# A change to a kernel

A Trainium2 kernel in Tile. Each change is traced through the code before it is run; then its result is given, and at the end why.

## The inputs

From the reference program:

~~~python
D_MODEL = 1024
BATCH = 1
SEQ = 512
DEPTH = 2
EPS = 1e-6
SSD_HEAD_DIM = 64
SSD_INNER = D_MODEL
SSD_HEADS = SSD_INNER // SSD_HEAD_DIM
SSD_GROUPS = 2
SSD_STATE = 128
SSD_CONV = 4
SSD_CHUNK = 128
SSD_XBC = SSD_INNER + 2 * SSD_GROUPS * SSD_STATE
MLA_HEADS = D_MODEL // 128
MLA_NOPE = 128
MLA_ROPE = 64
MLA_V = 128
MLA_Q_LORA = D_MODEL // 2
MLA_KV_LORA = D_MODEL // 4
MLA_QBLOCK = 128
ROPE_THETA = 10000.0
GDN_HEAD_K = 128
GDN_HEAD_V = 128
GDN_V_HEADS = D_MODEL // GDN_HEAD_V
GDN_QK_HEADS = GDN_V_HEADS // 2
GDN_CONV = 4
GDN_CHUNK = 64
GDN_QK = GDN_QK_HEADS * GDN_HEAD_K
GDN_VW = GDN_V_HEADS * GDN_HEAD_V
GDN_QKV = 2 * GDN_QK + GDN_VW
N_BRANCH = 3
D_FF = 4 * D_MODEL
IN_SIZES = (SSD_INNER, SSD_XBC, SSD_HEADS, MLA_Q_LORA, MLA_KV_LORA, MLA_ROPE,
            GDN_QKV, GDN_VW, GDN_V_HEADS, GDN_V_HEADS, N_BRANCH * D_MODEL)
kernel_name = 'hybrid_ssd_mla_gdn_parallel_block'
~~~

The reference program's inputs, by name, type and shape:

~~~text
x: float32 [1, 512, 1024]
positions: int32 [1, 512]
norm1_g: float32 [2, 1024]
w_in: float32 [2, 1024, 9568]
ssd_conv_w: float32 [2, 4, 1536]
ssd_conv_b: float32 [2, 1536]
ssd_dt_bias: float32 [2, 16]
ssd_a_log: float32 [2, 16]
ssd_d: float32 [2, 16]
ssd_norm_g: float32 [2, 1024]
mla_q_norm_g: float32 [2, 512]
mla_w_uq: float32 [2, 512, 1536]
mla_kv_norm_g: float32 [2, 256]
mla_w_ukv: float32 [2, 256, 2048]
gdn_conv_w: float32 [2, 4, 2048]
gdn_dt_bias: float32 [2, 8]
gdn_a_log: float32 [2, 8]
gdn_norm_g: float32 [2, 128]
w_ssd_out: float32 [2, 1024, 1024]
w_mla_out: float32 [2, 1024, 1024]
w_gdn_out: float32 [2, 1024, 1024]
w_out: float32 [2, 1024, 1024]
norm2_g: float32 [2, 1024]
w_up: float32 [2, 1024, 4096]
w_down: float32 [2, 4096, 1024]
final_norm_g: float32 [1024]
~~~

## The kernel

This version passes the check below. Parts that the changes do not touch are left out, as marked.

~~~python
import itertools
from contextlib import ExitStack, contextmanager
import numpy as np
import concourse.bass as bass
import concourse.tile as tile
from concourse import mybir
from concourse._compat import with_exitstack
F32 = mybir.dt.float32
F32R = mybir.dt.float32r
BF16 = mybir.dt.bfloat16
I32 = mybir.dt.int32
AF = mybir.ActivationFunctionType
ALU = mybir.AluOpType
AX = mybir.AxisListType
PSUM = bass.MemoryType.PSUM
DRAM = bass.MemoryType.DRAM
P = 128
S = 512
T = S // P
D = 1024
KD = D // P
EPS = 1e-6
O_SZ, O_XBC, O_DT, O_CQ, O_CKV, O_KR = 0, 1024, 2560, 2576, 3088, 3344
O_GQ, O_GK, O_GV, O_GZ, O_GB, O_GA, O_GATE = 3408, 3920, 4432, 5456, 6480, 6488, 6496
NBLK = 6
HALVES = (slice(0, S // 2), slice(S // 2, S))
PARAMS = ('gdn_conv_w', 'ssd_conv_w', 'ssd_conv_b', 'norm1_g', 'ssd_norm_g', 'mla_q_norm_g', 'mla_kv_norm_g',
          'gdn_norm_g', 'norm2_g')
ROWS = ('ssd_dt_bias', 'gdn_dt_bias', 'ssd_a_log', 'gdn_a_log', 'ssd_d')
# ... lines 30 to 44 left out
    inv = 10000.0 ** (-(np.arange(0, 64, 2).astype(np.float64)) / 64.0)
# ... lines 46 to 50 left out
def hybrid_kernel(ctx, tc, a, out, depth=2, taps=None):
# ... lines 52 to 54 left out
    def mk(pl, shape, dt, tag, bufs=None):
        return pl.tile(shape, dt, tag=tag, name=f"{tag}_{next(uid)}", bufs=bufs)
    def tap(name, ap):
        if taps and name in taps:
            sync.dma_start(taps[name], ap)
    def f32(ap):
        return ap.bitcast(F32)
    def bc_mid(ap, n):
        sh = list(ap.shape)
        return ap.unsqueeze(1).to_broadcast([sh[0], n] + sh[1:])
    def bc_last(ap, n):
        sh = list(ap.shape)
        return ap.unsqueeze(len(sh)).to_broadcast(sh + [n])
    cst = ctx.enter_context(tc.tile_pool(name="cst", bufs=1))
    sp = ctx.enter_context(tc.tile_pool(name="sp", bufs=1))
    wp = ctx.enter_context(tc.tile_pool(name="wp", bufs=4))
    lp = ctx.enter_context(tc.tile_pool(name="lp", bufs=1))
    ps_acc = ctx.enter_context(tc.tile_pool(name="ps_acc", bufs=4, space=PSUM))
    ps_sm = ctx.enter_context(tc.tile_pool(name="ps_sm", bufs=3, space=PSUM))
    dr = ctx.enter_context(tc.tile_pool(name="dr", bufs=1, space=DRAM))
    def acc_bank():
        return mk(ps_acc, [P, 512], F32, "acc")
    def y_bank():
        return mk(ps_sm, [P, 512], F32, "yt", 1)
    def sm_bank():
        return mk(ps_sm, [P, 512], F32, "sm")
    cm = a["cmats"]
    ct = mk(cst, [P, NBLK * P + 80], F32, "ct")
    def blk(i):
        return ct[:, i * P : (i + 1) * P]
# ... lines 85 to 95 left out
    def load_constants():
        sync.dma_start(ct[:, P : NBLK * P], cm[:, P : NBLK * P])
        sync.dma_start(inv_c, cm[:, (NBLK + 2) * P : (NBLK + 2) * P + 2])
        dve.tensor_copy(id_b, ident)
# ... lines 100 to 125 left out
    def split_half(raw, hold=None):
        n = raw.shape[1]
        hi, lo = hold or (mk(wp, [P, n], F32R, "whi"), mk(wp, [P, n], F32R, "wlo"))
        with tc.high_priority():
            act.copy(hi, raw)
            dve.tensor_tensor(lo, raw, f32(hi), ALU.subtract)
        return hi, lo
    def weights(w2d, c0, n, K, hold=None):
        kt = min(1024 // n, K // P)
        step = 512 // n
        for k0 in range(0, K // P, kt):
            raw = mk(wp, [P, kt * n], F32, "wraw", 2)
            sync.dma_start(raw.rearrange("p (k n) -> p k n", n=n),
                           w2d[k0 * P : (k0 + kt) * P, c0 : c0 + n].rearrange("(k p) n -> p k n", p=P))
            for q in range(0, kt, step):
                hi, lo = split_half(raw[:, q * n : (q + step) * n], hold and hold[k0 + q])
                v = lambda x: x.rearrange("p (k n) -> p k n", n=n)
                yield k0 + q, v(hi), v(lo)
    def mm3(o, ah, al, bh, bl, start, stop, more=False):
        pe.matmul(o, ah, bh, start=start, stop=False, skip_group_check=more)
        pe.matmul(o, ah, bl, start=False, stop=False, skip_group_check=more)
        pe.matmul(o, al, bh, start=False, stop=stop, skip_group_check=more)
    def dense_F(gen, cols, K, xh, xl, mid=None, banks=None):
        pss = banks or [acc_bank() for _ in cols]
        last = K // P - 1
        if mid:
            gen = list(gen)
            for i, hf in enumerate(HALVES):
                for ps, c in zip(pss, cols):
                    for k0, wh, wl in gen:
                        for k in range(wh.shape[1]):
                            kk = k0 + k
                            mm3(ps[:, hf], wh[:, k, c], wl[:, k, c], xh[kk][:, hf], xl[kk][:, hf], kk == 0, kk == last)
                if i == 0:
                    mid()
            return pss
        for k0, wh, wl in gen:
            for ps, c in zip(pss, cols):
                for k in range(wh.shape[1]):
                    a_, b_ = wh[:, k, c], wl[:, k, c]
                    mm3(ps[: a_.shape[1], :], a_, b_, xh[k0 + k], xl[k0 + k], k0 + k == 0, k0 + k == last)
        return pss
    def tiles(n):
        return [slice(i, i + P) for i in range(0, n, P)]
    def dense_T(gen, n, K, xh, xl, evac, cols=lambda w: w, mid=None, hook=None):
        pss = [acc_bank()[:, :n] for _ in range(T)]
        last = K // P - 1
        def part(w, ts):
            k0, wh, wl = w
            for t in ts:
                tok = slice(t * P, (t + 1) * P)
                for k in range(wh.shape[1]):
                    kk = k0 + k
                    mm3(pss[t], xh[kk][:, tok], xl[kk][:, tok], cols(wh[:, k, :]), cols(wl[:, k, :]), kk == 0, kk == last)
        if hook:
            gen = list(gen)
            for t in range(T):
                for w in gen:
                    part(w, (t,))
                evac(t, pss[t])
                hook(t)
            return
        if mid:
            lead = [next(gen) for _ in range(4)]
            for w in lead:
                part(w, (0, 1))
            mid()
            for w in lead:
                part(w, (2, 3))
        for w in gen:
            part(w, range(T))
        for t in range(T):
            evac(t, pss[t])
    def split_act(hi, lo, src):
        with tc.high_priority(30):
            act.copy(hi, src)
            dve.tensor_tensor(lo, src, f32(hi), ALU.subtract)
    def split_gain(hi, lo, ps, g):
        act.activation(hi, ps, AF.Copy, scale=g)
        dve.scalar_tensor_tensor(lo, ps, g, f32(hi), ALU.mult, ALU.subtract)
    def rsq(o, ss, scale, eps, exp=None):
        dve.tensor_scalar(o, ss, scale, eps, ALU.mult, ALU.add)
        pool.tensor_tensor(o, o, (exp if exp is not None else nhalf)[:, : o.shape[1]], ALU.pow)
    def silu2(o, x):
        act.activation(o, x, AF.Tanh, scale=0.5)
        dve.scalar_tensor_tensor(o, o, 1.0, x, ALU.add, ALU.mult)
    def hilo_tags(pl, base, n=KD, w=S):
        return ([mk(pl, [P, w], F32R, f"{base}h{k}") for k in range(n)],
                [mk(pl, [P, w], F32R, f"{base}l{k}") for k in range(n)])
    def square(o, x, pl, tag, bufs=2):
        jk = mk(pl, [P, 512], F32, tag, bufs)
        act.activation(jk, x, AF.Square, accum_out=o)
    def row_scale(ss):
        rs = mk(sp, [P, 1], F32, "nrs", 4)
        dve.tensor_tensor(rs, ss[:, 0:1], ss[:, 1:2], ALU.add)
        rsq(rs, rs, 1.0 / D, EPS)
        return rs
    def norm_half(i, xs, ssq, gcol, pl, hs, ls, tag="xr", bufs=4):
        xr = []
        for t in (2 * i, 2 * i + 1):
# ... lines 226 to 235 left out
    def load_params(ly):
        pc = mk(sp, [P, 155], F32, "pc", 2)
        prow = mk(sp, [P, 64], F32, "prow", 2)
        if ly == 0:
            act.dma_start(pc, a["pcols"][ly])
        else:
            sync.dma_start(pc, a["pcols"][ly])
            sync.dma_start(prow, a["prows"][ly].partition_broadcast(P))
        return pc, prow
    h_pool = ExitStack()
    hpl = h_pool.enter_context(tc.tile_pool(name="hp", bufs=1, reuse_waits="tile"))
# ... lines 247 to 249 left out
    def in_order(start):
        last = {}
        for i in nc.cur_bb.bb.instructions[start:]:
            if i.engine in last:
                tc.add_manual_dep(i, last[i.engine], mybir.DependencyInfo(mybir.DependencyClass.NoSync, mybir.DependencyReason.DATA),
                                  reason="in_order")
            last[i.engine] = i.name
        return [next(i for i in reversed(nc.cur_bb.bb.instructions) if i.engine == e.engine) for e in (act, dve)]
# ... lines 258 to 262 left out
    def spin(n):
        for i in range(n):
            pe.matmul(ps_warm, warm[:, :P], warm, start=True, stop=True)
# ... lines 266 to 273 left out
    def load_x(t):
        for i in range(2):
            hf = slice(i * 512, (i + 1) * 512)
            sync.dma_start(xt[:, t, hf], xsrc[t * P : (t + 1) * P, hf])
    def load_w(i):
        sync.dma_start(raws[i].rearrange("p (k n) -> p k n", n=512),
                       a["w_in"][0][2 * i * P : (2 * i + 2) * P, O_CQ : O_CQ + 512].rearrange("(k p) n -> p k n", p=P))
    def squares(t):
        for i in range(2):
            square(ssq[t][:, i : i + 1], xt[:, t, i * 512 : (i + 1) * 512], hpl, "hj")
        rs[t] = row_scale(ssq[t])
    def scale(t):
        xr[t] = mk(hpl, [P, D], F32, "xr", 4)
        dve.tensor_scalar(xr[t], xt[:, t], rs[t], None, ALU.mult)
    def split_w(*ks):
        for k in ks:
            hi, lo = split_half(raws[k // 2][:, k % 2 * 512 : k % 2 * 512 + 512], hold[k])
            first[k] = hi, lo
    def turn(g):
        banks = [sm_bank() for _ in range(3)] + [y_bank()]
        tok = HALVES[g]
        for b in range(4):
            for q in range(2):
                for j in range(2):
                    c = q * 256 + j * P
                    pe.transpose(banks[b][:, c : c + P], xr[2 * g + j][:, (b + 4 * q) * P : (b + 4 * q + 1) * P], ident)
        def put(*ks):
            for k in ks:
                split_gain(xh[k][:, tok], xl[k][:, tok], banks[k % 4][:, k // 4 * 256 : k // 4 * 256 + 256], params[0][:, 124 + k : 125 + k])
        piece[g] = put
    def products(ts, *ks):
        for k in ks:
            for t in ts:
                tok = slice(t * P, (t + 1) * P)
                mm3(cq_ps[t], xh[k][:, tok], xl[k][:, tok], *first[k], k == 0, k == KD - 1)
# ... lines 309 to 346 left out
    for ly in range(depth):
# ... lines 348 to 354 left out
        def behind():
            with ExitStack() as es:
                for i in ends if ly == 0 else ():
                    es.enter_context(tc.issue_after(i))
                yield
# ... lines 360 to 368 left out
            def second_half():
                norm_half(1, [xt[:, t] for t in range(T)], ssq, lambda k: col(g_n1 + k), xpl, xh, xl)
# ... lines 371 to 373 left out
        ml = mp.enter_context(tc.tile_pool(name="ml", bufs=1, reuse_waits="tile"))
# ... lines 375 to 423 left out
        def cum_rows(pl):
# ... lines 425 to 436 left out
            W = mk(pl, [P, T, P], F32R, "cw")
            M = mk(pl, [P, T, 4, P], F32R, "cm")
# ... lines 439 to 448 left out
        def seg_exp(pl, o, t, h0):
            w = mk(pl, [P, P], F32R, "sg", 2)
            dve.tensor_scalar(w, f32(cum[0][:, t]), sel[:, h0 // 4 : h0 // 4 + 1], None, ALU.mult)
            ps = sm_bank()
            pe.matmul(ps, w, cum[1][:, t].rearrange("p i l -> p (i l)"), start=True, stop=True)
            of = o.rearrange("p i l -> p (i l)")
            act.activation(of, ps, AF.Relu, scale=-1.0)
            act.activation(of, of, AF.Exp, scale=-1.0)
        mixed = [None] * KD
        def out_proj(w2d, br, yh, yl, pl, part=range(4)):
            for dp in part:
                tg = []
                for ps in dense_F(weights(w_in, O_GATE + br * D + dp * 256, 256, D), tiles(256), D, xh, xl):
                    t_ = mk(pl, [P, S], F32, "cva", 2)
                    act.activation(t_, ps, AF.Tanh, scale=0.5)
                    tg.append(t_)
                for j, ps in enumerate(dense_F(weights(w2d, dp * 256, 256, D), tiles(256), D, yh, yl)):
                    d = 2 * dp + j
                    if mixed[d] is None:
                        mixed[d] = mk(lp, [P, S], F32, "mix", 8)
                        dve.scalar_tensor_tensor(mixed[d], tg[j], 1.0, ps, ALU.add, ALU.mult)
                    else:
                        dve.scalar_tensor_tensor(tg[j], tg[j], 1.0, ps, ALU.add, ALU.mult)
                        dve.tensor_tensor(mixed[d], mixed[d], tg[j], ALU.add)
# ... lines 473 to 491 left out
        def ck_out(t, ps):
            act.copy(ck_tok[t], ps[:, :256])
            dve.tensor_copy(kr[:, t], bc_mid(ps[:, 256:320], 2))
            dve.tensor_copy(sv[:, t], ps[:, 320:352])
# ... lines 496 to 499 left out
        def rope(src):
            sw_ = mk(lp, [P, S], F32, "mix", 8)
            for i in range(4):
                act.dma_start(sw_[32 * i : 32 * i + 32], src[32 * (i ^ 1) : 32 * (i ^ 1) + 32])
            ta = mk(lp, [P, S], F32, "mix", 8)
            dve.tensor_tensor(ta, src, cosT, ALU.mult)
            dve.tensor_tensor(sw_, sw_, sinT, ALU.mult)
            dve.tensor_tensor(ta, ta, sw_, ALU.add)
            return ta
        kd = mk(lp, [P, S], F32, "mix", 8)
        ps = sm_bank()
        for t in range(T):
            pe.transpose(ps[:, t * P : (t + 1) * P], kr[:, t].rearrange("p i n -> p (i n)"), ident)
        act.copy(kd, ps)
        kpe = rope(kd)
        kph = mk(ml, [P, S], F32R, "kph")
        kps = mk(ml, [P, S], F32R, "kps")
        act.copy(kph, kpe)
        act.copy(kps[:64], kpe[:64])
        dve.tensor_tensor(kps[64:], kpe[64:], f32(kph[64:]), ALU.subtract)
        pts = [mk(ml, [P, S], F32R, f"pt{i}") for i in range(2)]
# ... lines 521 to 525 left out
        scale = (128 + 64) ** -0.5
        yh, yl = hilo_tags(lp, "y")
        for hp in range(4):
            def q_weights():
                for k0 in (0, 2):
# ... lines 531 to 533 left out
                    for k in range(2):
# ... lines 535 to 538 left out
                        pv = lambda x: x[:, 256:].rearrange("p (h n) -> p h n", h=2)
                        act.copy(nv(hi), rv[:, :, :P])
                        act.copy(pv(hi), rv[:, :, P:])
                        dve.tensor_tensor(nv(lo), rv[:, :, :P], f32(nv(hi)), ALU.subtract)
                        dve.tensor_tensor(pv(lo), rv[:, :, P:], f32(pv(hi)), ALU.subtract)
                        yield k0 + k, hi.unsqueeze(1), lo.unsqueeze(1)
            *pq, pp = dense_F(q_weights(), tiles(384), 512, cqh, cql)
            def head_tiles(pss, nm, c=None):
                res = []
                for ps in pss:
                    hi = mk(ml, [P, S], F32R, nm + "h", 3)
                    lo = mk(ml, [P, S], F32R, nm + "l", 3)
                    if c is None:
                        split_act(hi, lo, ps)
                    else:
                        act.mul(hi, ps, c)
                        dve.scalar_tensor_tensor(lo, ps, c, f32(hi), ALU.mult, ALU.subtract)
                    res.append((hi, lo))
                return res
            qs = head_tiles(pq, "q", scale)
            qp = mk(ml, [P, S], F32, "qp")
            act.mul(qp, pp, scale)
# ... lines 561 to 565 left out
            for j in range(2):
                half, other = (slice(64 * i, 64 * i + 64) for i in (j, 1 - j))
                act.copy(qps[j][half], qr[half])
                dve.tensor_tensor(qpl[j][half], qr[half], f32(qps[j][half]), ALU.subtract)
                act.copy(qps[j][other], qd[other])
            wkv = list(weights(a["mla_w_ukv"][ly], hp * 512, 512, 256))
            with tc.high_priority(30):
                ks = head_tiles(dense_F(wkv, [slice(0, P), slice(256, 256 + P)], 256, ckh, ckl), "k")
            vs = [[mk(ml, [P, T, P], F32R, nm, 2) for nm in ("vh", "vl")] for _ in range(2)]
            def ev(t, ps):
                for j in range(2):
                    split_act(*(x[:, t, :] for x in vs[j]), ps[:, j * P : (j + 1) * P])
            dense_T(wkv, 256, 256, ckh, ckl, ev, lambda w: w.rearrange("p (h n) -> p h n", h=2)[:, :, P:])
            for j in range(2):
                qh, ql = qs[j]
                kh, kl = ks[j]
                pn = []
                for t in range(T):
# ... lines 584 to 586 left out
                    o = ps[:, :n]
                    pe.matmul(o, qh[:, tok], kh[:, :n], start=True, stop=False)
                    pe.matmul(o, qh[:, tok], kl[:, :n], start=False, stop=False)
                    pe.matmul(o, ql[:, tok], kh[:, :n], start=False, stop=False)
                    pe.matmul(o, qps[j][:, tok], kps[:, :n], start=False, stop=False)
                    pe.matmul(o, qpl[j][:, tok], kph[:, :n], start=False, stop=False)
                    pe.matmul(ps[:, t * P : n], id_b, am_b[:, : n - t * P], start=False, stop=True)
                    n = (t + 1) * P
                    o = ps[:, :n]
                    mx = mk(sp, [P, 1], F32, "mx", 8)
                    dve.tensor_reduce(mx, o, AX.X, ALU.max, negate=True)
                    pt_ = mk(ml, [P, (t + 1) * P], F32, f"pn{t}", 2)
                    sm = mk(sp, [P, 1], F32, "sme", 8)
                    act.activation(pt_[:, :n], o, AF.Exp, bias=mx, accum_out=sm)
                    dve.reciprocal(sm, sm)
                    dve.tensor_scalar(pt_[:, :n], pt_[:, :n], sm, None, ALU.mult)
                    pn.append(pt_)
                po = y_bank()
                for kbs in ((0,), (1,), (3, 2)):
# ... lines 606 to 611 left out
                    if len(kbs) == 1:
# ... lines 613 to 615 left out
                        parts = [(kbs[0], kbs[0] * P, 0)]
                    else:
                        th, tl = pts
                        split_act(th[:, P:], tl[:, P:], ps[:, :n])
                        parts = [(2, 2 * P, 2 * P), (3, 2 * P, 0)]
                    for kb, c0, c in parts:
                        v_h, v_l = (x[:, kb, :] for x in vs[j])
                        o = po[:, c0:]
                        w = S - c0
                        pe.matmul(o, v_h, th[:, c : c + w], start=kb == 0, stop=False)
                        pe.matmul(o, v_h, tl[:, c : c + w], start=False, stop=False)
                        pe.matmul(o, v_l, th[:, c : c + w], start=False, stop=kb == T - 1)
                split_act(yh[2 * hp + j], yl[2 * hp + j], po)
                tap(f"oT{2 * hp + j}", f32(yh[2 * hp + j]))
            if hp == 0:
                dec, ndec, beta, dtq, dsk, g24 = step_sizes()
        mp.close()
        y_mla = (yh, yl)
        def conv_silu(pl, ps, taps_, bias, o):
            acc = mk(pl, [P, S], F32, "cva", 2)
            with tc.high_priority():
                if bias is None:
                    act.activation(acc, ps, AF.Copy, scale=taps_[3])
                else:
                    act.activation(acc, ps, AF.Identity, scale=taps_[3], bias=bias)
                for d in (1, 2, 3):
                    dve.scalar_tensor_tensor(acc[:, d:], ps[:, : S - d], taps_[3 - d], acc[:, d:], ALU.mult, ALU.add)
                silu2(o, acc)
        def silu_T(pl, c0, o):
            dense_T(weights(w_in, c0, 512, D), 512, D, xh, xl, lambda t, ps: silu2(o[:, t, :], ps))
        bp = ExitStack()
        br = bp.enter_context(tc.tile_pool(name="br", bufs=1, reuse_waits="tile"))
        def ssd_group(g, yh, yl):
            h0 = 8 * g
            xs = mk(br, [P, T, 512], F32, "tok", 5)
            z = mk(br, [P, T, 512], F32, "tok", 5)
            bt = mk(br, [P, S], F32, "ft", 6)
            ctl = mk(br, [P, S], F32, "ft", 6)
            btok = mk(br, [P, T, P], F32, "kt", 2)
            def conv(ps, c, o):
                conv_silu(br, ps, [sconv(j, c) for j in range(4)], col(sconv_b + c), o)
            for which, c in ((bt, 8 + g), (ctl, 10 + g)):
                (ps,) = dense_F(weights(w_in, O_XBC + c * P, P, D), tiles(P), D, xh, xl)
                conv(ps, c, which)
            ps = sm_bank()
            for t in range(T):
                pe.transpose(ps[:, t * P : (t + 1) * P], bt[:, t * P : (t + 1) * P], ident)
            act.activation(btok.rearrange("p t n -> p (t n)"), ps, AF.Copy, scale=0.25)
            for cp in range(2):
                for j, pj in enumerate(dense_F(weights(w_in, O_XBC + 512 * g + 256 * cp, 256, D), tiles(256), D, xh, xl)):
                    xf = mk(br, [P, S], F32, "ft4", 2)
                    conv(pj, 4 * g + 2 * cp + j, xf)
                    ps = sm_bank()
                    for t in range(T):
                        pe.transpose(ps[:, t * P : (t + 1) * P], xf[:, t * P : (t + 1) * P], ident)
                    act.copy(xs[:, :, (2 * cp + j) * P : (2 * cp + j + 1) * P], ps.rearrange("p (t n) -> p t n", t=T))
            silu_T(br, O_SZ + 512 * g, z)
            hv8 = lambda x: x.rearrange("p (h n) -> p h n", h=8)
            ss = mk(sp, [P, T], F32, "sss")
            st = None
            for t in range(T):
                tok = slice(t * P, (t + 1) * P)
                e2 = [mk(br, [P, 4, P], F32, "eE", 2) for _ in range(2)]
                for q in range(2):
                    seg_exp(br, e2[q], t, h0 + 4 * q)
                ps = sm_bank()
                pe.matmul(ps[:, :P], bt[:, tok], ctl[:, tok], start=True, stop=True)
                cb = mk(br, [P, P], F32, "gk", 2)
                dve.scalar_tensor_tensor(cb, ps[:, :P], 0.25, incl, ALU.mult, ALU.mult)
                for e in e2:
                    dve.tensor_tensor(e, e, bc_mid(cb, 4), ALU.mult)
                xd = mk(br, [P, 512], F32, "wk0")
                dve.tensor_tensor(hv8(xd), hv8(xs[:, t, :]), bc_last(dtq[:, t, h0 : h0 + 8], 64), ALU.mult)
                py = sm_bank()
                for h in range(8):
                    pe.matmul(py[:, h * 64 : (h + 1) * 64], e2[h // 4][:, h % 4, :], xd[:, h * 64 : (h + 1) * 64], start=True, stop=True)
                y = mk(br, [P, 512], F32, "wk1")
                dve.tensor_tensor(hv8(y), hv8(xs[:, t, :]), bc_last(dsk[:, h0 : h0 + 8], 64), ALU.mult)
                dve.tensor_tensor(y, y, py, ALU.add)
                if t > 0:
                    po = sm_bank()
                    pe.matmul(po, ctl[:, tok], st, start=True, stop=True)
                    y2 = mk(br, [P, 512], F32, "wk2")
                    dve.tensor_tensor(hv8(y2), hv8(po), bc_last(dec[:, 0, t, h0 : h0 + 8], 64), ALU.mult)
                    dve.tensor_tensor(y, y, y2, ALU.add)
                if t < T - 1:
                    xe = mk(br, [P, 512], F32, "wk3")
                    dve.tensor_tensor(hv8(xe), hv8(xd), bc_last(dec[:, 1, t, h0 : h0 + 8], 64), ALU.mult)
                    pst = sm_bank()
                    pe.matmul(pst, btok[:, t, :], xe, start=True, stop=True)
                    sn = mk(br, [P, 512], F32, "st", 2)
                    if t == 0:
                        act.copy(sn, pst)
                    else:
                        dve.tensor_tensor(hv8(sn), hv8(st), bc_last(dec[:, 2, t, h0 : h0 + 8], 64), ALU.mult)
                        dve.tensor_tensor(sn, sn, pst, ALU.add)
# ... lines 712 to 719 left out
            for c in range(4):
                k = 4 * g + c
                ps = y_bank()
                for t in range(T):
                    pe.transpose(ps[:, t * P : (t + 1) * P], z[:, t, c * P : (c + 1) * P], ident)
                split_gain(yh[k], yl[k], ps, col(g_ssd + k))
                tap(f"yssd{k}", f32(yh[k]))
        hv = lambda x: x.rearrange("p (h n) -> p h n", h=4)
        prs = lambda x: x.rearrange("p (i j) n -> p i j n", i=2)
        bc_j = lambda x: x.unsqueeze(2).to_broadcast([P, 2, 2, P])
        def gconv_silu(ps, c, o):
            conv_silu(br, ps, [gconv(j, c) for j in range(4)], None, o)
        def key_tiles(c0):
            res = [mk(br, [P, S], F32, "ft", 6) for _ in range(2)]
            for i, ps in enumerate(dense_F(weights(w_in, O_GQ + c0 * P, 256, D), tiles(256), D, xh, xl)):
                gconv_silu(ps, c0 + i, res[i])
            return res
        def gdn_matrix(u):
# ... lines 738 to 741 left out
            for t in range(T):
                tok = slice(t * P, (t + 1) * P)
                pg = sm_bank()
                for i in range(2):
                    pe.matmul(pg[:, i * P : (i + 1) * P], kT[i][:, tok], kT[i][:, tok], start=True, stop=True)
                gk = mk(br, [P, 2, P], F32, f"wk{t}")
                for i in range(2):
                    dve.scalar_tensor_tensor(gk[:, i], hv(pg)[:, i], 1.0, ident, ALU.mult, ALU.mult, accum_out=ssq[:, i, t : t + 1])
                dve.tensor_tensor(gk, hv(pg)[:, 0:2], bc_mid(nstrict, 2), ALU.mult)
                gks.append(gk)
            dve.tensor_scalar(ssq, ssq, 4.0 * EPS, None, ALU.add)
            ork = mk(sp, [P, 2, T], F32, "gork", 2)
# ... lines 754 to 762 left out
            for t in range(T):
                e = mk(br, [P, 4, P], F32, "eE", 2)
                seg_exp(br, e, t, hd0)
                sync.dma_start(d_e[u, t], e.rearrange("p i l -> p (i l)"))
# ... lines 767 to 775 left out
            return kT, ork, cc, cd, nt
        def gdn_blocks(nts):
            nb, xb = (mk(br, [P, 32, 32], F32, n) for n in ("bA", "bB"))
            sync.dma_start(nb, d_n.rearrange("u h b i j -> (u h b) i j"))
            xf = xb.rearrange("p i j -> p (i j)")
            pool.memset(xf, 0.0)
            pool.memset(xf[:, ::33], 1.0)
            for m in range(31):
                pd = mk(br, [P, 31 - m, m + 1], F32, "gQ", 2)
                dve.tensor_tensor(pd, bc_last(nb[:, m, m + 1 :], m + 1), bc_mid(xb[:, m, : m + 1], 31 - m), ALU.mult)
                dve.tensor_tensor(xb[:, m + 1 :, : m + 1], xb[:, m + 1 :, : m + 1], pd, ALU.add)
            xbt = nb
            dve.tensor_copy(xbt, xb.rearrange("p i j -> p j i"))
            sync.dma_start(d_x.rearrange("u h b i j -> (u h b) i j"), xb)
            sync.dma_start(d_y.rearrange("u h b i j -> (u h b) i j"), xbt)
            xs = [mk(br, [P, 16, 64], F32, n) for n in ("bA", "bB")]
            for u in range(2):
                pool.memset(xs[u][:32, :, 32:], 0.0)
                for b, c in ((0, 0), (1, 32), (2, 0)):
                    sync.dma_start(xs[u][32 * b : 32 * b + 32, :, c : c + 32], d_x[u][:, b].rearrange("h i j -> i h j"))
                ntf = nts[u].rearrange("p t h n -> p (t h) n")
                for b in range(4):
                    sl = slice(32 * b, 32 * b + 32)
                    sync.dma_start(ntf[sl, :, sl], d_y[u][:, b].rearrange("h i j -> i h j"))
            return xs
        def gdn_inverses(nts, xs):
            N = [nt.rearrange("p t h n -> p (t h) n") for nt in nts]
            EV = [slice(64 * p_, 64 * p_ + 32) for p_ in range(2)]
            OD = [slice(64 * p_ + 32, 64 * p_ + 64) for p_ in range(2)]
            v32 = lambda x: x.rearrange("p (h n) -> p h n", n=32)
            v64 = lambda x: x.rearrange("p (h n) -> p h n", n=64)
            qs, hs = [], [[], []]
            for u in range(2):
                ps = sm_bank()
                q = mk(br, [P, 512], F32, "eE", 2)
                for ev_, od in zip(EV, OD):
                    for i in range(16):
                        pe.matmul(ps[od, i * 32 : (i + 1) * 32], N[u][ev_, i, od], xs[u][ev_, i, :32], start=True, stop=True)
                act.copy(q[OD[0]], ps[OD[0]])
                dve.tensor_copy(q[OD[1]], ps[OD[1]])
                qs.append(q)
            for u in range(2):
                ps = sm_bank()
                q = qs[u]
                for p_, (ev_, od) in enumerate(zip(EV, OD)):
                    for i in range(16):
                        c = slice(i * 32, (i + 1) * 32)
                        pe.matmul(ps[ev_, c], q[od, c], N[u][od, i, od], start=True, stop=True)
                        if p_ == 0:
                            pe.matmul(ps[od, c], N[u][od, i, od], q[od, c], start=True, stop=True)
                dve.tensor_copy(xs[u][OD[0], :, :32], v32(ps[OD[0]]))
                for ev_, od in zip(EV, OD):
                    act.copy(N[u][ev_, :, od], v32(ps[ev_]))
            for u in range(2):
                for i0 in (0, 8):
                    ps = sm_bank()
                    q = mk(br, [P, 512], F32, "eE", 2)
                    for i in range(8):
                        pe.matmul(ps[64:, i * 64 : (i + 1) * 64], N[u][:64, i0 + i, 64:], xs[u][:64, i0 + i, :], start=True, stop=True)
                    (dve.tensor_copy if i0 else act.copy)(q[64:], ps[64:])
                    ps = sm_bank()
                    for i in range(8):
                        pe.matmul(ps[:64, i * 64 : (i + 1) * 64], q[64:, i * 64 : (i + 1) * 64], N[u][64:, i0 + i, 64:], start=True, stop=True)
                    act.copy(N[u][:64, i0 : i0 + 8, 64:], v64(ps[:64]))
        def gdn_unit(u, kT, ork, cc, cd, Yt, yh, yl):
            hd0 = 16 + 4 * u
            qT = key_tiles(2 * u)
            pss = sm_bank()
            for i in range(2):
                sq = mk(br, [P, S], F32, "ft4", 2)
                act.activation(sq, qT[i], AF.Square)
                for t in range(T):
                    pe.matmul(pss[:, i * T + t : i * T + t + 1], sq[:, t * P : (t + 1) * P], ones[:, 0:1], start=True, stop=True)
            ssq = mk(sp, [P, 2, T], F32, "gss", 2)
            dve.tensor_scalar(ssq.rearrange("p i t -> p (i t)"), pss[:, :8], 4.0 * EPS, None, ALU.add)
            rq = mk(sp, [P, 2, T], F32, "grq", 2)
            pool.tensor_tensor(rq.rearrange("p i t -> p (i t)"), ssq.rearrange("p i t -> p (i t)"), nhalf[:, :8], ALU.pow)
            ktok = [mk(br, [P, T, P], F32, "kt", 2) for i in range(2)]
            for i in range(2):
                ps = sm_bank()
                for t in range(T):
                    pe.transpose(ps[:, t * P : (t + 1) * P], kT[i][:, t * P : (t + 1) * P], ident)
                act.copy(ktok[i].rearrange("p t n -> p (t n)"), ps)
            v = mk(br, [P, T, 512], F32, "tok", 5)
            gz = mk(br, [P, T, 512], F32, "tok", 5)
            for i in range(2):
                for j, pj in enumerate(dense_F(weights(w_in, O_GV + (4 * u + 2 * i) * P, 256, D), tiles(256), D, xh, xl)):
                    h = 2 * i + j
# ... lines 864 to 874 left out
            for t in range(T):
                tok = slice(t * P, (t + 1) * P)
                Y = Yt[:, t]
                e = mk(br, [P, 4, P], F32, "eE", 2)
                sync.dma_start(e.rearrange("p i l -> p (i l)"), d_e[u, t])
                pg = sm_bank()
                for i in range(2):
                    pe.matmul(pg[:, i * P : (i + 1) * P], kT[i][:, tok], qT[i][:, tok], start=True, stop=True)
                gk = mk(br, [P, 2, P], F32, "gk", 2)
                dve.tensor_tensor(gk, hv(pg)[:, 0:2], bc_mid(incl, 2), ALU.mult)
# ... lines 885 to 887 left out
                if t > 0:
                    pk = sm_bank()
                    for i in range(2):
                        pe.matmul(pk[:, i * 256 : (i + 1) * 256], kT[i][:, tok], st[:, i * 256 : (i + 1) * 256], start=True, stop=True)
                    for h in range(4):
                        dve.scalar_tensor_tensor(hv(r)[:, h], hv(pk)[:, h], ndec[:, t, 4 * u + h : 4 * u + h + 1], hv(r)[:, h], ALU.mult, ALU.add)
                pw = sm_bank()
                prev = None
                for h in (3, 2, 1, 0):
                    m = pe.matmul(pw[:, h * P : (h + 1) * P], Y[:, h, :], r[:, h * P : (h + 1) * P], start=True, stop=True)
                    if prev is not None:
                        tc.add_manual_dep(m.ins, prev, mybir.DependencyInfo(mybir.DependencyClass.NoSync, mybir.DependencyReason.DATA),
# ... lines 900 to 904 left out
                if t < T - 1:
# ... lines 906 to 909 left out
                    for i in range(2):
                        pe.matmul(pS[:, i * 256 : (i + 1) * 256], ktok[i][:, t, :], vd[:, i * 256 : (i + 1) * 256], start=True, stop=True)
                    sn = mk(br, [P, 512], F32, "st", 2)
                    if t == 0:
                        act.copy(sn, pS)
                    else:
                        for h in range(4):
                            dve.scalar_tensor_tensor(hv(sn)[:, h], hv(st)[:, h], hdec(2, t, h), hv(pS)[:, h], ALU.mult, ALU.add)
                po = sm_bank()
                for h in range(4):
                    pe.matmul(po[:, h * P : (h + 1) * P], pt_[:, h, :], vn[:, h * P : (h + 1) * P], start=True, stop=True)
                o = mk(br, [P, 512], F32, "wk3")
                if t > 0:
                    pq = sm_bank()
                    for i in range(2):
                        pe.matmul(pq[:, i * 256 : (i + 1) * 256], qT[i][:, tok], st[:, i * 256 : (i + 1) * 256], start=True, stop=True)
                    act.copy(o, po)
                    for h in range(4):
                        dve.scalar_tensor_tensor(hv(o)[:, h], hv(pq)[:, h], hdec(0, t, h), hv(o)[:, h], ALU.mult, ALU.add)
                else:
                    act.copy(o, po)
                st = sn
                for h in range(4):
# ... lines 933 to 935 left out
                for j in range(2):
                    dve.tensor_scalar(rqt.rearrange("p (i j) -> p i j", j=2)[:, :, j], rq[:, :, t], 128.0 ** -0.5, None, ALU.mult)
                ms = mk(sp, [P, 4], F32, "gms", 2)
                dve.tensor_tensor(ms, ss[:, t, :], rqt, ALU.mult)
                dve.tensor_tensor(ms, ms, rqt, ALU.mult)
                rsq(ms, ms, 1.0 / 128, EPS)
                dve.scalar_tensor_tensor(ms, ms, 0.5, rqt, ALU.mult, ALU.mult)
                for h in range(4):
                    gzh = hv(gz[:, t, :])[:, h]
                    dve.scalar_tensor_tensor(gzh, gzh, ms[:, h : h + 1], hv(o)[:, h], ALU.mult, ALU.mult)
            for c in range(4):
                k = 4 * u + c
                ps = y_bank()
                for t in range(T):
                    pe.transpose(ps[:, t * P : (t + 1) * P], gz[:, t, c * P : (c + 1) * P], ident)
                split_gain(yh[k], yl[k], ps, col(g_gdn))
                tap(f"ygdn{k}", f32(yh[k]))
        cum[:] = cum_rows(br)
        d_n, d_x, d_y = (mk(dr, [2, 16, 4, 32, 32], F32, n, 2) for n in ("d_n", "d_x", "d_y"))
        d_e = mk(dr, [2, T, P, 512], F32, "d_e", 2)
        mats = [gdn_matrix(u) for u in range(2)]
        nts = [m[4] for m in mats]
        blocks = gdn_blocks(nts)
        ys = hilo_tags(lp, "y")
        ssd_group(0, *ys)
        gdn_inverses(nts, blocks)
        out_proj(a["w_mla_out"][ly], 1, *y_mla, br, (0, 1))
        ssd_group(1, *ys)
        out_proj(a["w_mla_out"][ly], 1, *y_mla, br, (2, 3))
        out_proj(a["w_ssd_out"][ly], 0, *ys, br)
        yg = hilo_tags(lp, "y")
        for u in range(2):
            gdn_unit(u, *mats[u], *yg)
        out_proj(a["w_gdn_out"][ly], 2, *yg, br)
        bp.close()
        h_pool = ExitStack()
        hpl = h_pool.enter_context(tc.tile_pool(name="hp", bufs=1, reuse_waits="tile"))
        h = mk(hpl, [P, T, D], F32, "h")
        for t in range(T):
            sync.dma_start(h[:, t, :], xsrc[t * P : (t + 1) * P, :])
        mh, mlo = hilo_tags(lp, "y")
        for d in range(KD):
            split_act(mh[d], mlo[d], mixed[d])
        last = ly == depth - 1
        hts = [h[:, t] for t in range(T)]
        ssq = [mk(sp, [P, 2], F32, "nss", 4) for _ in range(T)]
        xh, xl = hilo_tags(lp, "x")
        n2 = lambda i, pl, *tag: norm_half(i, hts, ssq, lambda k: col(g_n2 + k), pl, xh, xl, *tag)
        with tc.tile_pool(name="wo", bufs=1, reuse_waits="tile") as wo:
            for c in range(2):
                def ev(t, ps):
                    hs_ = h[:, t, c * 512 : (c + 1) * 512]
                    dve.scalar_tensor_tensor(hs_, ps, 0.5, hs_, ALU.mult, ALU.add)
                    square(ssq[t][:, c : c + 1], hs_, wo, "hj")
                hold = list(zip(*hilo_tags(wo, "w"))) if c == 1 else None
                hook = (lambda t: t == 2 and n2(0, wo, "xr", 2)) if c == 1 else None
                dense_T(weights(a["w_out"][ly], c * 512, 512, D, hold), 512, D, mh, mlo, ev, hook=hook)
        h_ssq = [mk(sp, [P, 2], F32, "nss", 4) for _ in range(T)]
# ... lines 994 to 996 left out
        def finish(t):
            sync.dma_start(hd[t * P : (t + 1) * P, :], h[:, t, :])
        with tc.tile_pool(name="ff", bufs=1, reuse_waits="tile") as fp:
            fk = lambda x: x.rearrange("p (k n) -> p k n", k=2)
            def up(qd, after):
                (yh, yl), mx = hilo_tags(lp, "y"), [mk(lp, [P, S], F32R, "mix", 8) for _ in range(8)]
                fx = [mk(fp, [P, S], F32R, f"fx{i}") for i in range(4)]
                ops = {}
                for i, n in enumerate(("a11", "a12", "a22", "s1")):
                    ops[n] = [(yh[2 * i + e], yl[2 * i + e]) for e in range(2)]
                ops["s2"], ops["s3"] = ([(mx[4 * i + 2 * e], mx[4 * i + 2 * e + 1]) for e in range(2)] for i in range(2))
                ops["s4"] = [(fx[2 * e], fx[2 * e + 1]) for e in range(2)]
                def put(n, e, src):
                    split_act(*(fk(x) for x in ops[n][e]), src)
                def comb(n, e, x, y, op):
                    s = fk(mk(fp, [P, S], F32, "fs", 3))
                    dve.tensor_tensor(s, x, y, op)
                    put(n, e, s)
                    return s
                fs = []
                for c in range(4):
                    f = mk(fp, [P, 2 * S], F32, "f", 4)
                    mid = (lambda: n2(1, fp, "f", 4)) if qd == c == 0 else None
                    banks = None
                    if qd > 0 and c < 2:
                        banks = [sm_bank(), sm_bank() if c else y_bank()]
                    for j, ps in enumerate(dense_F(weights(a["w_up"][ly], qd * 1024 + c * 256, 256, D), tiles(256), D, xh, xl, mid, banks)):
                        act.activation(f[:, j * S : (j + 1) * S], ps, AF.Relu)
                    act.activation(f, f, AF.Square)
                    t0, t1 = (fk(f)[:, :, hf] for hf in HALVES)
                    fs.append((t0, t1))
                    if c < 2:
                        put("a11", c, t0)
                        comb("s3", c, t0, t1, ALU.subtract)
                    else:
                        e = c - 2
                        put("a12", e, t0)
                        s = comb("s1", e, fs[e][1], t1, ALU.subtract)
                        s = comb("s2", e, s, fs[e][0], ALU.subtract)
                        def rest(e=e, t0=t0, t1=t1, s=s):
                            comb("s4", e, t0, s, ALU.add)
                            put("a22", e, t1)
# ... lines 1039 to 1044 left out
                def plus(o, x, y):
                    for q in (slice(0, 1024), slice(1024, 2048)):
                        dve.tensor_tensor(o[:, q], x[:, q], y[:, q], ALU.add)
                def after(c):
                    i, j = ((0, 0), (0, 1), (1, 1), (1, 0))[c]
                    b[i, j] = mk(fp, [P, 4 * 512], F32, f"wr{i}{j}")
                    rows, cols = (slice(o + 512 * e, o + 512 * (e + 1)) for o, e in ((qd * D, i), (0, j)))
                    sync.dma_start(b[i, j].rearrange("p (k n) -> p k n", k=4), a["w_down"][ly][rows, cols].rearrange("(k p) n -> p k n", p=P))
                    if c == 2:
                        b["p1"] = mk(fp, [P, 4 * 512], F32, "wp1")
                        plus(b["p1"], b[0, 0], b[0, 1])
                    if c == 3:
                        plus(b[0, 1], b[0, 1], b[1, 1])
                return b, after
            def down(qd, ops, b, rest):
                x, z = ([acc_bank() for _ in range(2)] for _ in range(2))
                def product(ps, n, raw, start, i, j, op, done):
                    w = []
                    for k in range(4):
                        w.append(split_half(raw(k)))
                        if done == 2 and qd == 3:
                            continue
# ... lines 1067 to 1079 left out
                def mul(ps, n, w, k, t, start):
                    ah, al = (o[:, k % 2 * 256 + t * P : k % 2 * 256 + (t + 1) * P] for o in ops[n][k // 2])
                    mm3(ps[t], ah, al, *w[k], start and k == 0, k == 3, not start)
# ... lines 1083 to 1092 left out
                of = lambda o: lambda k: o[:, k * 512 : (k + 1) * 512]
                product(x, "a11", of(b11), True, 0, 0, ALU.add, 0)
                rest()
                product(z, "s1", of(p1), True, 1, 1, ALU.add, 0)
                p4 = b11
                for q, o in enumerate(halves):
# ... lines 1099 to 1113 left out
            def last_product(ps, op, raw, gb):
                NS = mybir.DependencyInfo(mybir.DependencyClass.NoSync, mybir.DependencyReason.DATA)
# ... lines 1116 to 1120 left out
                def store(r, c, eng=sync):
                    eng.dma_start(out[0][rows(r), c], hr(r, c))
                def add_square(t, c, ss):
                    hs_, n = hr(2 + t, c), c.stop - c.start
                    dve.tensor_tensor(hs_, hs_, ps[t][:, c], ALU.add)
                    jk = mk(fp, [P, S], F32, "fs", 3)
                    if n == 256:
                        dve.scalar_tensor_tensor(jk[:, :n], hs_, 1.0, hs_, ALU.mult, ALU.mult, accum_out=ss)
                    else:
                        act.activation(jk[:, :n], hs_, AF.Square, accum_out=ss)
# ... lines 1131 to 1136 left out
                A, B = slice(0, 256), slice(256, 512)
# ... lines 1138 to 1166 left out
                for i in nc.cur_bb.bb.instructions[start:]:
                    if i.engine in prev:
                        tc.add_manual_dep(i, prev[i.engine], NS, reason="in_order")
# ... lines 1170 to 1176 left out
        if not last:
            xpl = h_pool.enter_context(tc.tile_pool(name="xp", bufs=1, reuse_waits="tile"))
# ... lines 1179 to 1181 left out
_INS = ['x', 'positions', 'w_in', 'mla_w_uq', 'mla_w_ukv', 'w_ssd_out', 'w_mla_out', 'w_gdn_out', 'w_out', 'w_up',
        'w_down', 'final_norm_g']
def lay_out(inputs):
    v = {n: np.asarray(x) for n, x in inputs.items()}
    res = {n: np.ascontiguousarray(v[n]) for n in _INS}
    depth = v["w_in"].shape[0]
    cols = np.concatenate([v[n].reshape(depth, -1, P) for n in PARAMS], axis=1)
    res["pcols"] = np.ascontiguousarray(cols.transpose(0, 2, 1))
    res["prows"] = np.concatenate([v[n] for n in ROWS], axis=1)
    res["w_ck"] = np.concatenate([v["w_in"][:, :, c : c + n] for c, n in ((O_CKV, 256), (O_KR, 64), (O_DT, 16), (O_GA, 8), (O_GB, 8))], axis=2)
    res["cmats"] = shape_constants()
    return res
def kernel(**inputs):
# ... lines 1195 to 1198 left out
    for name, v in lay_out(inputs).items():
        arrays[f"in_{name}_dram"] = v
        args[name] = nc.dram_tensor(f"in_{name}_dram", v.shape, mybir.dt.from_np(v.dtype), kind="ExternalInput").ap()
    out = nc.dram_tensor("out_0_dram", (1, S, D), F32, kind="ExternalOutput").ap()
# ... lines 1203 to 1207 left out
~~~

## The check

Each version is built for the chip and then run in the instruction-level simulator with its race detector on. The run must end, and the outputs must be finite and agree with the reference within bounds. A version can fail by a data race, a semaphore race, a deadlock, NaN or inf, wrong values, a read of memory that it has not written, or a refusal by the build. The simulator fills memory that was never written with NaN and refuses most reads of bytes that still belong to an earlier tile. Tile gives a tile its slot at its first write; tiles of one tag take their slots in the order in which the code first writes them, while other ready work may be reordered; a deadlock over slots is found when the kernel is built.

## Change 1, to the kernel above

~~~diff
--- before.py
+++ after.py
@@ -645,7 +645,7 @@
             dense_T(weights(w_in, c0, 512, D), 512, D, xh, xl, lambda t, ps: silu2(o[:, t, :], ps))
         bp = ExitStack()
         br = bp.enter_context(tc.tile_pool(name="br", bufs=1, reuse_waits="tile"))
-        def ssd_group(g, yh, yl):
+        def ssd_group(g, yh, yl, between):
             h0 = 8 * g
             xs = mk(br, [P, T, 512], F32, "tok", 5)
             z = mk(br, [P, T, 512], F32, "tok", 5)
@@ -657,6 +657,7 @@
             for which, c in ((bt, 8 + g), (ctl, 10 + g)):
                 (ps,) = dense_F(weights(w_in, O_XBC + c * P, P, D), tiles(P), D, xh, xl)
                 conv(ps, c, which)
+                next(between, None)
             ps = sm_bank()
             for t in range(T):
                 pe.transpose(ps[:, t * P : (t + 1) * P], bt[:, t * P : (t + 1) * P], ident)
@@ -669,6 +670,7 @@
                     for t in range(T):
                         pe.transpose(ps[:, t * P : (t + 1) * P], xf[:, t * P : (t + 1) * P], ident)
                     act.copy(xs[:, :, (2 * cp + j) * P : (2 * cp + j + 1) * P], ps.rearrange("p (t n) -> p t n", t=T))
+                next(between, None)
             silu_T(br, O_SZ + 512 * g, z)
             hv8 = lambda x: x.rearrange("p (h n) -> p h n", h=8)
             ss = mk(sp, [P, T], F32, "sss")
@@ -804,8 +806,8 @@
             OD = [slice(64 * p_ + 32, 64 * p_ + 64) for p_ in range(2)]
             v32 = lambda x: x.rearrange("p (h n) -> p h n", n=32)
             v64 = lambda x: x.rearrange("p (h n) -> p h n", n=64)
-            qs, hs = [], [[], []]
-            for u in range(2):
+            held = []
+            def seed(u):
                 ps = sm_bank()
                 q = mk(br, [P, 512], F32, "eE", 2)
                 for ev_, od in zip(EV, OD):
@@ -813,10 +815,10 @@
                         pe.matmul(ps[od, i * 32 : (i + 1) * 32], N[u][ev_, i, od], xs[u][ev_, i, :32], start=True, stop=True)
                 act.copy(q[OD[0]], ps[OD[0]])
                 dve.tensor_copy(q[OD[1]], ps[OD[1]])
-                qs.append(q)
-            for u in range(2):
+                held.append(q)
+            def pairs(u):
                 ps = sm_bank()
-                q = qs[u]
+                q = held.pop(0)
                 for p_, (ev_, od) in enumerate(zip(EV, OD)):
                     for i in range(16):
                         c = slice(i * 32, (i + 1) * 32)
@@ -826,17 +828,28 @@
                 dve.tensor_copy(xs[u][OD[0], :, :32], v32(ps[OD[0]]))
                 for ev_, od in zip(EV, OD):
                     act.copy(N[u][ev_, :, od], v32(ps[ev_]))
+            def left(u, i0):
+                ps = sm_bank()
+                q = mk(br, [P, 512], F32, "eE", 2)
+                for i in range(8):
+                    pe.matmul(ps[64:, i * 64 : (i + 1) * 64], N[u][:64, i0 + i, 64:], xs[u][:64, i0 + i, :], start=True, stop=True)
+                (dve.tensor_copy if i0 else act.copy)(q[64:], ps[64:])
+                held.append(q)
+            def right(u, i0):
+                ps = sm_bank()
+                q = held.pop(0)
+                for i in range(8):
+                    pe.matmul(ps[:64, i * 64 : (i + 1) * 64], q[64:, i * 64 : (i + 1) * 64], N[u][64:, i0 + i, 64:], start=True, stop=True)
+                act.copy(N[u][:64, i0 : i0 + 8, 64:], v64(ps[:64]))
+            for step in (seed, pairs):
+                for u in range(2):
+                    step(u)
+                yield
             for u in range(2):
-                for i0 in (0, 8):
-                    ps = sm_bank()
-                    q = mk(br, [P, 512], F32, "eE", 2)
-                    for i in range(8):
-                        pe.matmul(ps[64:, i * 64 : (i + 1) * 64], N[u][:64, i0 + i, 64:], xs[u][:64, i0 + i, :], start=True, stop=True)
-                    (dve.tensor_copy if i0 else act.copy)(q[64:], ps[64:])
-                    ps = sm_bank()
-                    for i in range(8):
-                        pe.matmul(ps[:64, i * 64 : (i + 1) * 64], q[64:, i * 64 : (i + 1) * 64], N[u][64:, i0 + i, 64:], start=True, stop=True)
-                    act.copy(N[u][:64, i0 : i0 + 8, 64:], v64(ps[:64]))
+                for step in (left, right):
+                    for i0 in (0, 8):
+                        step(u, i0)
+                    yield
         def gdn_unit(u, kT, ork, cc, cd, Yt, yh, yl):
             hd0 = 16 + 4 * u
             qT = key_tiles(2 * u)
@@ -957,10 +970,13 @@
         nts = [m[4] for m in mats]
         blocks = gdn_blocks(nts)
         ys = hilo_tags(lp, "y")
-        ssd_group(0, *ys)
-        gdn_inverses(nts, blocks)
+        ssd_group(0, *ys, iter(()))
+        inv = gdn_inverses(nts, blocks)
+        next(inv)
         out_proj(a["w_mla_out"][ly], 1, *y_mla, br, (0, 1))
-        ssd_group(1, *ys)
+        ssd_group(1, *ys, inv)
+        for _ in inv:
+            pass
         out_proj(a["w_mla_out"][ly], 1, *y_mla, br, (2, 3))
         out_proj(a["w_ssd_out"][ly], 0, *ys, br)
         yg = hilo_tags(lp, "y")
~~~

### Trace

1. The diff, in order.
   - `ssd_group` gains `between`, an iterator.
   - `next(between, None)` follows `conv` in the `which` loop: two trips, for `bt` and `ctl`.
   - `next(between, None)` also stands at `cp` depth, after the `j` loop: two trips.
   - `gdn_inverses` becomes a generator. `qs` becomes the FIFO `held`, and the loops become `seed`, `pairs`, `left` and `right`. Tags touched: `sm` (3 PSUM slots) and `eE` (2 slots of [P, 512] F32 in `br`). Data touched: `N[u]` and `xs[u]`.
   - The left/right work is regrouped: both `left` calls of a unit, a yield, both `right` calls, a yield.
   - Driver: `ssd_group(0)` gets an empty iterator. `next(inv)` runs before the first `out_proj`, `inv` goes into `ssd_group(1)`, and `for _ in inv` drains the rest.

2. Names and Python mechanics. Does any new name clash or stay undefined? `inv` is assigned in the function before its use, and the printed `inv = 10000.0 ** ...` belongs to a different, earlier function. `held` is a local list of the generator, only mutated through `append` and `pop(0)`, so no `nonlocal` is needed. `next(iter(()), None)` returns None, so `ssd_group(0)` emits what it emitted before. Nothing fails here.

3. Which stage runs at which call? The generator yields six times: Y1 after `seed(0)`, `seed(1)`; Y2 after `pairs(0)`, `pairs(1)`; Y3 after `left(0,0)`, `left(0,8)`; Y4 after `right(0,0)`, `right(0,8)`; Y5 after `left(1,0)`, `left(1,8)`; Y6 after `right(1,0)`, `right(1,8)`.
   - The driver's `next(inv)` runs to Y1.
   - Inside `ssd_group(1)` there are 2 + 2 = 4 calls: after `bt`, Y2; after `ctl`, Y3; after `cp = 0`, Y4; after `cp = 1`, Y5.
   - `for _ in inv` after the group runs to Y6.
   So `right(1,*)` is emitted after the whole of `ssd_group(1)`.

4. Is the FIFO order right? Y1 appends q of u=0, then of u=1; `pairs(0)` and `pairs(1)` pop them in that order. Y3 appends q(0,0), q(0,8); Y4 pops them in the order of `i0`. Y5 appends q(1,0), q(1,8); Y6 pops them likewise. Every `q` meets its own matmuls.

5. Does the regrouping alter data? `left(0,8)` now precedes `right(0,0)`. `left(0,8)` reads `N[0][:64, 8:16, 64:]` and `xs[0][:64, 8:16, :]`; `right(0,0)` writes `N[0][:64, 0:8, 64:]`. These are disjoint in `i`. `right` reads `N[u][64:, i0+i, 64:]`, which `pairs` finishes at Y2. Values are unchanged by the order.

6. Operands. The matmuls read SBUF `N`, `xs`, `q` and write PSUM; the copies run on ScalarE and VectorE. The Trainium skill's PSUM page lets both engines read PSUM, and the outputs are at most 512 F32 columns, one bank. No operand has a new shape.

7. Slots of `eE` over time; the tag has two. Before Y1, the tiles of `ssd_group(0)` are consumed by `pe.matmul(py[...], e2[h // 4][...], ...)`, so they can be released. Y1 fills both slots with the seed tiles. Do they block anything before Y2? The first `out_proj` uses tags `cva`, `mix` and the weight tags, and the `bt` part of `ssd_group(1)` uses `ft` and `cva`; none asks for `eE`. At Y2 `pairs` reads both seed tiles, which frees the slots. Y3 fills both, Y4 reads both, Y5 fills both with q(1,0) and q(1,8). Through Y5 each request follows the reads that free its slot.

8. After Y5 the group goes on to `silu_T` (accumulator banks and `z`), then the `t` loop. At t = 0: `e2 = [mk(br, [P, 4, P], F32, "eE", 2) for _ in range(2)]`, first written by `act.activation(of, ps, AF.Relu, scale=-1.0)` in `seg_exp`. Both slots hold q(1,0) and q(1,8). Their last readers are the matmuls `pe.matmul(ps[:64, ...], q[64:, ...], N[u][64:, i0 + i, 64:], ...)` in `right(1,0)` and `right(1,8)`, emitted only at Y6. So the first write of e2[0] needs a slot whose release depends on instructions later in the code.

9. Can those later matmuls be scheduled early, so that the slots come free? They are independent of the `ssd_group` arithmetic: their inputs are ready after Y5. But each writes `ps = sm_bank()`, and tiles of tag `sm` take their slots in code order. The `sm` tiles ahead of `right(1,0)` include all those of the `t` loop.
   - t = 0, q = 0: `ps` of `seg_exp` takes an `sm` slot. Its reader is the Relu, stuck for `eE`.
   - t = 0, q = 1: a second `ps`, likewise stuck.
   - `ps` for `cb`: a third; its reader `dve.scalar_tensor_tensor(cb, ...)` writes `gk`, which is free, so this slot can come back.
   - `py`: takes that slot, but its matmuls read `e2`, which has no slot.
   At t = 0, then, three `sm` slots cannot all move on, and many `sm` tiles of t = 0 to 3 stand before the one of `right(1,0)`.

10. The cycle: Relu into e2[0] waits for the release of q(1,0); that waits for the matmuls of `right(1,0)`; those wait for their `sm` turn, behind the `sm` tile of the stuck `seg_exp` and all later ones of the group; that tile is freed only after the Relu. Could the omitted lines near the end of `ssd_group` break it? They come after the first `e2` write and cannot advance `right(1,*)`, whose emission is in the driver.

11. Is the same hold present elsewhere? In the version before the change each `q` of the last stage was read directly after being written, with no other `eE` request between, so a slot always came back. For u = 0 the new version reads its tiles at Y4, ahead of the `t` loop, which is sound. Only the unit-1 pair crosses it, since four calls are one short of the five remaining stages.

12. Weighing. Names, FIFO order, data order and operands hold. The hold of both `eE` slots across the `t` loop of `ssd_group(1)` is met on every schedule, because the order of first writes within `eE` and within `sm` is fixed. No wrong value or race can arise first, since slot assignment happens at build. The forecast is a slot deadlock found by the build.

Verdict before the run: it deadlocks (chance of passing: 4 in 100).

### Result

The version deadlocked.

~~~text
DeadlockException: Deadlock detected!
Tile wk0_1018_4469 (needed by I-4470, InstTensorTensor from kernel.py::690) is waiting for a slot of tag 'wk0' of pool 'br' (bufs=1); all of that tag's slots are held by wk0_1003_4426.
Tile wk1_1020_4480 (needed by I-4481, InstTensorTensor from kernel.py::695) is waiting for a slot of tag 'wk1' of pool 'br' (bufs=1); all of that tag's slots are held by wk1_1005_4437.
Tile eE_995_4406 (needed by I-4412, InstActivation from kernel.py::455) is waiting for a slot of tag 'eE' of pool 'br' (bufs=2); all of that tag's slots are held by eE_967_4236, eE_969_4247.
Tile sg_1029_4500 (needed by I-4501, InstTensorScalarPtr from kernel.py::451) is waiting for a slot of tag 'sg' of pool 'br' (bufs=2); all of that tag's slots are held by sg_1012_4451, sg_1014_4457.
Tile cva_1159_5158 (needed by I-5159, InstActivation from kernel.py::463) is waiting for a slot of tag 'cva' of pool 'br' (bufs=2); all of that tag's slots are held by cva_1133_5010, cva_1134_5012.
Tile acc_1161_5162 (needed by I-5170, InstMatmult from kernel.py::145) is waiting for a slot of tag 'acc' of pool 'ps_acc' (bufs=4); all of that tag's slots are held by acc_1135_5014, acc_1136_5015, acc_1147_5088, acc_1148_5089.
Tile whi_1169_5200 (needed by I-5202, InstTensorCopy from kernel.py::130) is waiting for a slot of tag 'whi' of pool 'wp' (bufs=4); all of that tag's slots are held by whi_1143_5052, whi_1145_5068, whi_1164_5166, whi_1166_5182.
Tile wraw_1180_5272 (needed by I-5273, InstDMACopy from kernel.py::138) is waiting for a slot of tag 'wraw' of pool 'wp' (bufs=2); all of that tag's slots are held by wraw_1168_5198, wraw_1175_5238.
If the tiles on a line above must be live at the same time, raise bufs= for their tag or give some of them another tag.
  line 1219, in kernel: with tile.TileContext(nc) as tc:
~~~

## Trying a fix

Steps 8 to 10 found it: eE_995_4406, wanted by activation I-4412, is the first e2 tile; eE_967_4236 and eE_969_4247 are q(1,0) and q(1,8), whose right(1,*) readers come later in sm order. A fifth next before the t loop supplies them.

~~~diff
--- before.py
+++ after.py
@@ -673,4 +673,5 @@
                 next(between, None)
             silu_T(br, O_SZ + 512 * g, z)
+            next(between, None)
             hv8 = lambda x: x.rearrange("p (h n) -> p h n", h=8)
             ss = mk(sp, [P, T], F32, "sss")
~~~

The five calls in ssd_group(1) now carry the generator from Y1 to Y6, so right(1,0) and right(1,8) read both held eE tiles before e2 asks for a slot. Their two sm tiles are taken and read at once, and ssd_group(0) still gets None. The final loop over inv emits nothing more. The remaining risk is a second fault in left-out lines that the deadlock hid; no printed tag crosses another stage. Chance of passing: 93 in 100.

The patched version passed the check.

The run confirms the forecast: with a fifth resume before the `t` loop the check passes, though the patched version was not run on a chip. The patch cures the fault and keeps every stage; it gives up only the placing of `right(1,*)` after the group. "no printed tag crosses another stage" is false: `q` tiles of `eE` cross from Y1 to Y2, Y3 to Y4 and Y5 to Y6. No other printed place needs mending.

## Why change 1 failed

The deciding rule comes from the check: tiles of one tag are first written in code order. `right(1,*)` cannot overtake, because each call first writes an `sm` tile, and `py` of t = 0 stands ahead of it with matmuls that read an `e2` not yet written.

Before the change, each `q` of the last stage was written and read with no other `eE` request between. In the patched version `q(1,8)` still asks for its slot before `q(1,0)` is read, but the tag has two slots, and both tiles of unit 1 are read before `e2` asks for one.

On a chip. The build stops while the instructions are being ordered, so no program exists and nothing reaches a chip.

The trace in hindsight. Steps 8 to 10 decided it, resting on the count in step 3.

Step 9 is false where it says of `py` "takes that slot, but its matmuls read `e2`". A tile gets its slot at its first write, and `py` is never written, so it takes none. `right(1,*)` is held by the write order behind `py`; the message lists no tile waiting for an `sm` slot, which fits. Step 10 errs in the same way where it makes the freeing of the `sm` tile of `seg_exp` a link of the cycle: that tile is already written and blocks no later first write, and the two such tiles of t = 0 leave the third slot free. The link is that the Relu must write `e2` before `py` can be written.

The count of calls against stages, 4 against 5, recounts correctly. The result settles the doubt in step 10 about the omitted end of `ssd_group`: those lines did not break the cycle. The pass of the patched version shows that the deadlock hid no second fault that the check finds.

To carry over. When work is cut into generator stages that another routine resumes, count the resumes against the stages left. Check that tiles written in one stage and read in a later one do not hold slots that the code between needs, where the reader cannot run ahead of that code because a tile that it writes stands later in its own tag's write order.
